# A change to a kernel

A Trainium2 kernel in Tile for eight cores. Each change is traced through the code before it is run; then its result is given, and at the end why.

## The inputs

From the reference program:

~~~python
D_MODEL = 1024
BATCH = 1
SEQ = 512
DEPTH = 1
DEC_BATCH = 1
DEC_SEQ = 512
PAST_LEN = 128
D_POOL = 512
POOL_WINDOWS = (2, 4, 8, 16)
N_POOL_GROUPS = len(POOL_WINDOWS)
POOL_GROUP = D_POOL // N_POOL_GROUPS
D_HYENA = 512
HYENA_ORDER = 2
SHORT_CONV = 3
FILTER_EMB = 33
FILTER_HIDDEN = 64
DECAY_TARGET = 1e-2
FAST_DECAY_PCT = 0.3
SLOW_DECAY_PCT = 1.5
N_BRANCH = 2
D_IN = D_POOL + (HYENA_ORDER + 1) * D_HYENA + N_BRANCH * D_MODEL
PEER_HEADS = 8
PEER_NKEYS = 128
PEER_EXPERTS = PEER_NKEYS * PEER_NKEYS
PEER_DQ = 256
PEER_DHALF = PEER_DQ // 2
PEER_TOPK = 16
TOKEN_BLOCK = 128
EPS = 1e-6
kernel_name = "pool_hyena_peer_gated_encoder"
_drawn_inputs = setup_float32
def setup_float32(seed: int = 0) -> dict:
    key = jax.random.key(0)
    ks = jax.random.split(key, 26)
    f32 = jnp.float32
    nrm = lambda k, shape, scale: jax.random.normal(k, shape, f32) * scale
    L_ = DEPTH
    return {
        "x_prompt": nrm(ks[0], (BATCH, SEQ, D_MODEL), 1.0),
        "x_sample": nrm(ks[1], (DEC_BATCH, DEC_SEQ, D_MODEL), 1.0),
        "norm1_g": 1.0 + nrm(ks[2], (L_, D_MODEL), 0.05),
        "w_in": nrm(ks[3], (L_, D_MODEL, D_IN), D_MODEL ** -0.5),
        "pool_w": nrm(ks[4], (L_, N_POOL_GROUPS, POOL_GROUP, POOL_GROUP), POOL_GROUP ** -0.5),
        "pool_scale": 1.0 + nrm(ks[5], (L_, D_POOL), 0.1),
        "conv_w": nrm(ks[6], (L_, SHORT_CONV, (HYENA_ORDER + 1) * D_HYENA), SHORT_CONV ** -0.5),
        "conv_b": nrm(ks[7], (L_, (HYENA_ORDER + 1) * D_HYENA), 0.01),
        "filt_w1": nrm(ks[8], (L_, FILTER_EMB, FILTER_HIDDEN), FILTER_EMB ** -0.5),
        "filt_b1": nrm(ks[9], (L_, FILTER_HIDDEN), 0.1),
        "filt_f1": 1.0 + nrm(ks[10], (L_, FILTER_HIDDEN), 0.1),
        "filt_w2": nrm(ks[11], (L_, FILTER_HIDDEN, FILTER_HIDDEN), FILTER_HIDDEN ** -0.5),
        "filt_b2": nrm(ks[12], (L_, FILTER_HIDDEN), 0.1),
        "filt_f2": 1.0 + nrm(ks[13], (L_, FILTER_HIDDEN), 0.1),
        "filt_w3": nrm(ks[14], (L_, FILTER_HIDDEN, 2 * D_HYENA), 0.04 * FILTER_HIDDEN ** -0.5),
        "hyena_bias": nrm(ks[15], (L_, D_HYENA), 1.0),
        "w_pool_out": nrm(ks[16], (L_, D_POOL, D_MODEL), D_POOL ** -0.5),
        "w_hyena_out": nrm(ks[17], (L_, D_HYENA, D_MODEL), D_HYENA ** -0.5),
        "w_o": nrm(ks[18], (L_, D_MODEL, D_MODEL), D_MODEL ** -0.5),
        "norm2_g": 1.0 + nrm(ks[19], (L_, D_MODEL), 0.05),
        "peer_wq": nrm(ks[20], (L_, D_MODEL, PEER_HEADS * PEER_DQ), D_MODEL ** -0.5),
        "peer_keys": nrm(ks[21], (L_, PEER_HEADS, 2, PEER_NKEYS, PEER_DHALF), PEER_DHALF ** -0.5),
        "peer_u": nrm(ks[22], (L_, PEER_EXPERTS, D_MODEL), D_MODEL ** -0.5),
        "peer_v": nrm(ks[23], (L_, PEER_EXPERTS, D_MODEL), PEER_TOPK ** -0.5),
        "normf_g": 1.0 + nrm(ks[24], (D_MODEL,), 0.05),
    }
def setup_float32(seed=0):
    import zlib
    import numpy as np
    out = dict(_drawn_inputs(seed))
    spreads = {}
    factors = {'conv_b': 4.427, 'filt_b1': 3.514, 'filt_f1': 5.539, 'filt_b2': 3.551, 'filt_f2': 6.09}
    for name, (base, spread) in spreads.items():
        noise = np.random.default_rng([zlib.crc32(name.encode()), seed]).standard_normal(out[name].shape)
        drawn = base * np.exp(spread * noise) if base else spread * noise
        out[name] = __import__('jax').numpy.asarray(drawn.astype(out[name].dtype))
    for name, factor in factors.items():
        out[name] = (out[name] * factor).astype(out[name].dtype)
    return out
def setup_inputs():
    return {k: jnp.asarray(v).astype(jnp.bfloat16) for k, v in setup_float32(0).items()}
~~~

## The kernel

This version passes the check below. Parts that the changes do not touch are left out, as marked.

~~~python
import math
from contextlib import ExitStack
import ml_dtypes
import numpy as np
import concourse.tile as tile
from concourse import bass, mybir
BF = mybir.dt.bfloat16
F32 = mybir.dt.float32
I32 = mybir.dt.int32
OP = mybir.AluOpType
ACT = mybir.ActivationFunctionType
AX = mybir.AxisListType
GROUP = [list(range(8))]
EPS = 1e-6
DBG = []
def input_shard_spec():
    return {}
def _tables():
    bf = ml_dtypes.bfloat16
    n = np.arange(512)
    ang = np.pi * np.outer(2 * n + 1, 2 * n + 1) / 2048.0
    c4, s4 = np.cos(ang), np.sin(ang)
# ... lines 23 to 45 left out
    return dict(
# ... lines 47 to 52 left out
        iota=np.tile(np.arange(128), (128, 1)).astype(bf),
        iotai=np.tile(np.arange(128), (128, 1)).astype(np.int32),
        selg=np.stack([np.arange(128)[None, :] == 64 + 16 * np.arange(2)[:, None] + p // 8 for p in range(128)]).astype(bf),
        sel=np.stack([np.arange(240) == 112 + p % 16 for p in range(128)]).astype(bf),
    )
def kernel(tc, ins, outs):
    nc = tc.nc
    with ExitStack() as es:
        _body(tc, nc, ins, outs, es)
def _body(tc, nc, ins, outs, es):
    T = {k: nc.inline_tensor(np.ascontiguousarray(v), name="tab_" + k) for k, v in _tables().items()}
    pool = lambda n: es.enter_context(tc.sbuf_pool(name=n, bufs=1))
    misc = pool("misc")
    RA, RB, RC, RE, RF, RP, RU, RM = (pool(n) for n in ("ra", "rb", "rc", "re", "rf", "rp", "ru", "rm"))
    class Bump:
        def __init__(self, p, start=0):
            self.p, self.at = p, start
        def tile(self, shape, dt, name):
            n = int(np.prod(shape[1:])) * (2 if dt == BF else 4)
            t = self.p.tile(shape, dt, name=name, offset=self.at)
            self.at += -(-n // 32) * 32
            return t
# ... lines 75 to 77 left out
    def mm(shape=(128, 512), tag="mm"):
        return psum.tile(list(shape), F32, name=tag, tag=tag, bufs=2)
    def tp(shape=(128, 8, 128)):
        return psum.tile(list(shape), BF, name="tp", tag="tp", bufs=2)
    def dump(name, ap, dt=F32):
        if name in DBG:
            d = nc.dram_tensor(name, list(ap.shape), dt)
            nc.gpsimd.dma_start(out=d[:], in_=ap)
    V = nc.vector
    A = nc.scalar
    PE = nc.tensor
    SP = nc.sync
    ET = mybir.EngineType
    G = nc.gpsimd
    ident = misc.tile([128, 128], BF, name="ident")
    x = RP.tile([128, 4, 1024], BF, name="x", offset=0)
    xT = RP.tile([128, 8, 512], BF, name="xT", offset=8192)
    w4 = RP.tile([128, 8, 4, 128], BF, name="w4", offset=16384)
    cs = RP.tile([128, 2, 4, 512], BF, name="cs", offset=24576)
    Rr = RE.tile([128, 512], F32, name="Rr", offset=14336)
    Dg = RE.tile([128, 4, 128], F32, name="Dg", offset=16384)
    xg = RE.tile([128, 4, 1024], BF, name="xg", offset=18432)
    wg = RE.tile([128, 8, 512], BF, name="wg", offset=26624)
    g1r = RA.tile([128, 1024], BF, name="g1r", offset=8192)
    g2r = RA.tile([128, 1024], BF, name="g2r", offset=10240)
    mctx = ExitStack()
    mctx.enter_context(tc.manual_schedule(engines={ET.PE, ET.Activation, ET.DVE, ET.SP}))
    epst = misc.tile([128, 1], F32, name="epst")
    V.memset(epst[:], EPS)
    wrm = misc.tile([128, 1], F32, name="wrm")
    A.activation(wrm[:], epst[:], ACT.Sin)
    pid2 = A.partition_id()
    wb = C0.tile([128, 128], BF, "wb")
    V.memset(wb[:], 0.0)
    ones = C0.tile([128, 128], F32, "ones")
    V.memset(ones[:], 1.0)
    vr = C0.tile([13, 128], BF, "vr")
    vf = C0.tile([4, 64], BF, "vf")
    zf = RF.tile([33, 2, 512], BF, name="zf", offset=4096)
    fw1 = C0.tile([33, 64], BF, "fw1")
    fw2 = C0.tile([64, 64], BF, "fw2")
    fw3 = C0.tile([64, 3, 128], BF, "fw3")
    SP.dma_start(out=ident[:], in_=T["eye"][:])
    SP.dma_start(out=g1r[:], in_=ins["norm1_g"][0:1, :].to_broadcast([128, 1024]))
    pid = SP.partition_id()
# ... lines 123 to 129 left out
    def load_w4(j, eng=SP, gg=g):
        eng.dma_start(out=w4[:, :, j], in_=w4v[:, :, j, bass.ds(gg, 1), :].rearrange("p k a c -> p k (a c)"))
    for k, nm in enumerate(("filt_f1", "filt_b1", "filt_f2", "filt_b2")):
        A.dma_start(out=vf[k:k + 1], in_=ins[nm][:, :])
    A.dma_start(out=fw1[:], in_=ins["filt_w1"][0])
    load_w4(3, A, g2)
    load_w4(2)
    SP.dma_start(out=zf[:], in_=T["z"][:].rearrange("(b e) t -> e b t", b=2))
    SP.dma_start(out=vr[0:9], in_=ins["conv_w"][0].rearrange("k (j g c) -> (k j) g c", g=4, c=128)[:, bass.ds(g, 1), :].rearrange("j g c -> j (g c)"))
    SP.dma_start(out=vr[9:12], in_=ins["conv_b"][0].rearrange("(j g c) -> j g c", g=4, c=128)[:, bass.ds(g, 1), :].rearrange("j g c -> j (g c)"))
    SP.dma_start(out=vr[12:13], in_=ins["pool_scale"][0].rearrange("(g c) -> g c", c=128)[bass.ds(g, 1), :])
    load_w4(1)
    SP.dma_start(out=fw2[:], in_=ins["filt_w2"][0])
    load_w4(0)
    for ab in range(2):
        SP.dma_start(out=cs[:, ab], in_=T["cs"][:, ab])
    SP.dma_start(out=fw3[:, 0:2], in_=ins["filt_w3"][0].rearrange("h (a g c) -> h a g c", a=2, g=4)[:, :, bass.ds(g, 1), :].rearrange("h a g c -> h a (g c)"))
    dec = RF.tile([128, 4, 128], BF, name="dec", offset=6144)
    SP.dma_start(out=dec[:], in_=T["dec"][bass.ds(g, 1)].rearrange("g p a c -> p (g a) c"))
    ks = RB.tile([128, 2, 4, 512], BF, name="ks", offset=16384)
    for ab in range(2):
        SP.dma_start(out=ks[:, ab], in_=T["ks"][:, ab])
    biasr = C0.tile([128, 128], BF, "biasr")
    SP.dma_start(out=biasr[:], in_=ins["hyena_bias"][0].rearrange("(g c) -> g c", c=128)[bass.ds(g, 1), :].to_broadcast([128, 128]))
    SP.dma_start(out=wg[:], in_=ins["w_in"][0, :, 2048:4096].rearrange("(k p) (g c) -> p k g c", p=128, g=4)[:, :, bass.ds(g, 1), :].rearrange("p k g c -> p k (g c)"))
    band = RF.tile([128, 4, 144], BF, name="band", offset=0)
    SP.dma_start(out=band[:], in_=T["band"][bass.ds(g, 1)].rearrange("g p a c -> p (g a) c"))
    pw = RC.tile([128, 128], BF, name="pw", offset=24576 + 6144)
    SP.dma_start(out=pw[:], in_=ins["pool_w"][0, bass.ds(g, 1)].rearrange("g c d -> (g c) d"))
    xo = misc.tile([128, 1024], BF, name="xo")
    wpo = RB.tile([128, 4, 1024], BF, name="wpo", offset=0)
    who = RB.tile([128, 4, 1024], BF, name="who", offset=8192)
    wo = RB.tile([128, 8, 1024], BF, name="wo", offset=16384)
    keys = RP.tile([128, 16, 128], BF, name="keys", offset=16384)
    SP.dma_start(out=wpo[:], in_=ins["w_pool_out"][0].rearrange("(k p) n -> p k n", p=128))
    SP.dma_start(out=who[:], in_=ins["w_hyena_out"][0].rearrange("(k p) n -> p k n", p=128))
    SP.dma_start(out=keys[:], in_=ins["peer_keys"][0].rearrange("h p (a k) c -> (h p a) k c", k=16))
    SP.dma_start(out=xo[0:64], in_=ins["x_prompt"][0, bass.ds(pid * 64, 64), :])
    SP.dma_start(out=xo[64:128], in_=ins["x_sample"][0, bass.ds(pid * 64, 64), :])
    SP.dma_start(out=g2r[:], in_=ins["norm2_g"][0:1, :].to_broadcast([128, 1024]))
    scratch = nc.dram_tensor("scratch", [4, 8], BF)
    def sp_after(i, ap):
        SP.dma_start(out=scratch[i:i + 1, 0:4], in_=ap)
    ust = {}
    UST = [(RP, 0), (RP, 4096), (RA, 12288), (RU, 0), (RU, 4096), (RP, 0), (RP, 4096), (RA, 12288)]
    def load_u(pr):
        p_, off = UST[pr]
        ust[pr] = u = p_.tile([128, 2, 1024], BF, name=f"ust{pr}", offset=off)
        SP.dma_start(out=u[:], in_=ins["peer_u"][0, bass.ds(pid * 2048 + pr * 256, 256)].rearrange("(i j) d -> j i d", i=2))
    UT = [None] * 16
    def ut_pe(i, tag="tp"):
        p = psum.tile([128, 8, 128], BF, name=tag, tag=tag, bufs=2)
        for k in range(8):
            PE.transpose(p[:, k], ust[i // 2][:, i % 2, k * 128:(k + 1) * 128], ident[:])
        return p
    def ut_ev(i, p, eng):
        UT[i] = RE.tile([128, 8, 128], BF, name=f"ut{i}", offset=i * 2048)
        (A.copy if eng is A else V.tensor_copy)(UT[i][:], p[:])
    mhalf = misc.tile([128, 1], F32, name="mhalf")
    V.memset(mhalf[:], -0.5)
    def rsqrt(out, a, b, r=slice(None)):
        G.tensor_tensor(out, a, b, OP.add)
        G.tensor_tensor(out, out, mhalf[r], OP.pow)
    def ut_block(i, eng):
        ut_ev(i, ut_pe(i), eng)
    def warm(n, t=None):
        p = mm((128, 4, 128))
        for b in range(n):
            PE.matmul(p[:, b % 4], lhsT=(t or wb)[:], rhs=(t or wb)[:], start=True, stop=True)
    ss = misc.tile([128, 4], F32, name="ss")
    rs = misc.tile([128, 4], F32, name="rs")
    def square(tt):
        junk = misc.tile([128, 8, 128], BF, name="junk", tag="junk")
        A.activation(junk[:].rearrange("p a b -> p (a b)"), x[:, tt], ACT.Square, scale=1.0 / 32, accum_out=ss[:, tt:tt + 1])
    def x_T(tt):
        p = tp() if tt < 2 else psum.tile([128, 8, 128], BF, name="mg", tag="mg", bufs=2)
        for k in range(8):
            PE.transpose(p[:, k], xg[:, tt, k * 128:(k + 1) * 128], ident[:])
        (V.tensor_copy if tt % 2 else A.copy)(xT[:, :, tt * 128:(tt + 1) * 128], p[:])
# ... lines 209 to 223 left out
    PU = [C0.tile([128, 514], BF, f"u{j}") for j in range(3)]
# ... lines 225 to 227 left out
    dg = C0.tile([128, 9, 128], BF, "dg")
    kpm = C0.tile([128, 4, 2, 128], BF, "kpm")
    Kr = C0.tile([128, 4, 128], BF, "Kr")
    Ki = C0.tile([128, 4, 128], BF, "Ki")
    bias5 = C0.tile([128, 128], F32, "bias5")
    fc = C0.tile([64, 4], F32, "fc")
    fcol = C0.tile([64, 4], F32, "fcol")
    FT = Bump(RC, C0.at)
    snd = RC.tile([128, 2, 8, 64], BF, name="snd", offset=24576)
    sgs = RC.tile([128, 4, 8, 64], BF, name="sgs", offset=24576 + 2048)
    E0, E1 = Bump(RE, 18432), Bump(RE, 10240)
    cv, pp = {}, {}
    def proj_mm(j, ks=range(8)):
        if 0 in ks:
            pp[j] = mm(tag="mm" if j == 0 else "mu")
        for k in ks:
            PE.matmul(pp[j][:], lhsT=w4[:, k, 1 + j], rhs=xT[:, k], start=(k == 0), stop=(k == 7))
    def proj_ev(j):
        V.tensor_tensor(PU[j][:, 1:513], pp[j][:], Rr[:], OP.mult)
    def conv(j):
        p = mm(tag="mg" if j == 1 else "mm")
        for k in range(3):
            PE.matmul(p[:], lhsT=dg[:, 3 * k + j], rhs=PU[j][:, k:k + 512], start=(k == 0), stop=(k == 2))
        cv[j] = p
    def row_scale(tt):
        rsqrt(rs[:, tt:tt + 1], ss[:, tt:tt + 1], epst[:])
        V.tensor_scalar(Dg[:, tt], ident[:], rs[:, tt:tt + 1], None, OP.mult)
# ... lines 255 to 265 left out
    MAG = float(1.5 * 2 ** 23)
    hc = [FT.tile([64, 512], BF, n) for n in ("hhi", "hlo", "fh2")]
    fu = FT.tile([64, 512], F32, "fu")
    frnd = FT.tile([64, 512], F32, "frnd")
    pf = {}
    def filt_mm(li):
        pf[li] = p = mm(tag="mg")
        if li == 0:
            for b in range(2):
                PE.matmul(p[0:64], lhsT=fw1[:], rhs=zf[:, b], start=(b == 0), stop=(b == 1))
        else:
            PE.matmul(p[0:64], lhsT=fw2[:], rhs=hc[0][:], start=True, stop=False)
            PE.matmul(p[0:64], lhsT=fw2[:], rhs=hc[1][:], start=False, stop=True)
    def filt_u(li):
        V.tensor_scalar(fu[:], pf[li][0:64], fcol[:, 2 * li:2 * li + 1], fcol[:, 2 * li + 1:2 * li + 2], OP.mult, OP.add)
    def filt_r(li):
        V.tensor_scalar(frnd[:], fu[:], MAG, -MAG, OP.add, OP.add)
        V.tensor_tensor(fu[:], fu[:], frnd[:], OP.subtract)
# ... lines 284 to 286 left out
    col = misc.tile([128, 13], F32, name="col")
# ... lines 288 to 298 left out
    xn = RP.tile([128, 8, 512], BF, name="xn", offset=0)
# ... lines 300 to 311 left out
    vb = E0.tile([128, 512], BF, "vb")
    zz = E0.tile([128, 512], BF, "zz")
    x0 = E0.tile([128, 512], BF, "x0")
    zt = E0.tile([128, 4, 128], BF, "zt")
# ... lines 316 to 333 left out
    for ab in range(2):
# ... lines 335 to 338 left out
        zb = E0.tile([128, 4, 128], BF, f"zb{ab}")
# ... lines 340 to 354 left out
    av = E1.tile([128, 4, 128], BF, "av")
    def spec(ft):
        pa = mm((128, 2, 128), tag="mg")
        for ab in range(2):
            for tt in range(4):
                PE.matmul(pa[:, ab], lhsT=ks[:, ab, tt, ft * 128:(ft + 1) * 128], rhs=kpm[:, tt, ab], start=(tt == 0), stop=(tt == 3))
        V.scalar_tensor_tensor(Kr[:, ft], pa[:, 0], 1.0 / 512, bias5[:], OP.mult, OP.add)
        V.tensor_scalar(Ki[:, ft], pa[:, 1], 1.0 / 512, None, OP.mult)
# ... lines 363 to 365 left out
    Yr = E0.tile([128, 4, 128], BF, "Yr")
    Yn = E0.tile([128, 4, 128], BF, "Yn")
    yt = E1.tile([128, 2, 4, 128], BF, "yt")
    pld = E1.tile([128, 512], BF, "pld")
    rcv = [M0.tile([128, 8, 64], BF, name=f"rcv{b}") for b in range(2)]
    sgr = M0.tile([128, 4, 8, 64], BF, name="sgr")
    kT = misc.tile([128, 16, 8, 16], BF, name="kT")
    def key_pe(hf, tag):
        p = psum.tile([128, 8, 128], BF, name=tag, tag=tag, bufs=2)
        for k in range(8):
            PE.transpose(p[:, k], keys[:, hf * 8 + k], ident[:])
        return p
    def key_ev(hf, p):
        A.copy(kT[:, :, :, hf * 8:hf * 8 + 8], p[:].rearrange("p k (l a) -> p l a k", a=8))
    with tc.collective(replica_groups=GROUP, shared_outs=[rcv[0][:], rcv[1][:], sgr[:]], sems=6) as cc:
        s = cc.sems
        def gate(b):
            p = mm(tag="mu")
            for k in range(8):
                PE.matmul(p[:], lhsT=wg[:, k, b * 128:(b + 1) * 128], rhs=xn[:, k], start=(k == 0), stop=(k == 7))
            A.activation(sgs[:, b].rearrange("p s t -> p (s t)"), p[:], ACT.Sigmoid)
            inc = cc.remote_dma_broadcast_einops(sgr[:, b], sgs[:, b], remote_sem=s[b], rearrange="R p S f -> S p R f")
            cc.wait_inc(s[b], inc, acquire=[sgr[:, b]])
# ... lines 389 to 416 left out
        wq = [RC.tile([128, 8, 512], BF, name=f"wq{c}", offset=c * 8192) for c in range(3)]
        def load_wq(c):
            SP.dma_start(out=wq[c][:], in_=ins["peer_wq"][0, :, c * 512:(c + 1) * 512].rearrange("(k p) n -> p k n", p=128))
# ... lines 420 to 433 left out
    xa = [RF.tile([128, 8, 8, 64 - 32 * b], BF, name=f"xa{b}", offset=b * 8192) for b in range(2)]
    xctx = ExitStack()
    xcc = xctx.enter_context(tc.collective(replica_groups=GROUP, shared_outs=[t[:] for t in xa], sems=2))
    wq.append(RC.tile([128, 8, 512], BF, name="wq3", offset=24576))
    load_wq(3)
    mT = M0.tile([128, 8, 128], BF, name="mT")
    sgv = sgr[:].rearrange("p b (s g) t -> p g b s t", s=2)
    mx, px = {}, {}
    for b, w in ((0, wpo), (1, who)):
        for hf in range(2):
            px[hf, b] = p = mm((128, 4, 128), tag=("mm", "mu")[b])
            mx[hf, b] = RA.tile([128, 4, 128], BF, name=f"mxt{hf}{b}", offset=2048 + (hf * 2 + b) * 1024)
# ... lines 446 to 450 left out
    def mul(hf, b, d0, d1):
        V.tensor_tensor(mx[hf, b][:, d0:d1].rearrange("p b (s t) -> p b s t", s=2),
                        px[hf, b][:, d0:d1].rearrange("p b (s t) -> p b s t", s=2), sgv[:, 2 * b + hf, d0:d1], OP.mult)
    def add(hf, d0, d1):
        V.tensor_tensor(mT[:, hf * 4 + d0:hf * 4 + d1], mx[hf, 0][:, d0:d1], mx[hf, 1][:, d0:d1], OP.add)
    mul(0, 0, 0, 3)
# ... lines 457 to 466 left out
    h = misc.tile([128, 1024], F32, name="h")
    hg = RA.tile([128, 1024], F32, name="hg", offset=4096)
    ss2 = misc.tile([128, 2], F32, name="ss2")
# ... lines 470 to 474 left out
    for hf in range(2):
        hs = slice(hf * 512, (hf + 1) * 512)
        V.tensor_tensor(h[:, hs], ph[hf][:], xo[:, hs], OP.add)
        junk = misc.tile([128, 8, 128], BF, name="junk", tag="junk")
# ... lines 479 to 482 left out
    rs2 = misc.tile([128, 1], F32, name="rs2")
    A.activation(rs2[:], ss2[:, 1:2], ACT.Sqrt, bias=ss2[:, 0:1])
    V.reciprocal(rs2[:], rs2[:])
    xno2 = misc.tile([128, 1024], BF, name="xno2", tag="xno")
    xoT2 = misc.tile([128, 8, 128], BF, name="xoT2", tag="xnoT")
# ... lines 488 to 490 left out
    for hf in (1, 0):
        p = psum.tile([128, 8, 128], BF, name="mu", tag="mu", bufs=2)
# ... lines 493 to 506 left out
    gscr = nc.dram_tensor("gscr", [32, 256], I32)
    xscr = nc.dram_tensor("xscr", [32, 8, 1024], BF)
    gp = [misc.tile([128, 2, 16], I32, name=f"gp{c}") for c in range(2)]
    dots = [misc.tile([128, 16], F32, name=f"dots{c}") for c in range(2)]
    gact = [misc.tile([128, 16], F32, name=f"gact{c}") for c in range(2)]
    selg = misc.tile([128, 2, 128], BF, name="selg")
    xbc = [RM.tile([128, 1024], BF, name=f"xbc{c}", offset=c * 2048) for c in range(2)]
    iota = misc.tile([128, 128], BF, name="iota")
    iotai = misc.tile([128, 128], I32, name="iotai")
    sel = misc.tile([128, 240], BF, name="sel")
    nfg = misc.tile([128, 1024], BF, name="nfg")
    SP.dma_start(out=iotai[:], in_=T["iotai"][:])
    hhl = RP.tile([128, 2, 1024], BF, name="hhl", offset=28672)
    hb = misc.tile([128, 1], F32, name="hb")
    V.memset(hb[:], 0.5)
    qT = M1.tile([128, 16, 128], BF, name="qT")
    sc = RA.tile([128, 16, 128], F32, name="sc", offset=0)
    tv = misc.tile([128, 16, 16], F32, name="tv")
    def q_part(c):
        p = mm((128, 4, 128))
        for b in range(4):
            for k in range(8):
                PE.matmul(p[:, b], lhsT=wq[c][:, k, b * 128:(b + 1) * 128], rhs=xoT2[:, k], start=(k == 0), stop=(k == 7))
        A.copy(qT[:, 4 * c:4 * c + 4], p[:])
    def s_part(c):
        p = mm((128, 4, 128), tag="mg")
        for b in range(4):
            PE.matmul(p[:, b], lhsT=qT[:, 4 * c + b], rhs=kT[:, 4 * c + b].rearrange("p a k -> p (a k)"), start=True, stop=True)
        V.scalar_tensor_tensor(sc[:, 4 * c:4 * c + 4].bitcast(I32), p[:].bitcast(I32), -128,
                               iotai[:].unsqueeze(1).to_broadcast([128, 4, 128]), OP.bitwise_and, OP.bitwise_or)
        for l in range(4 * c, 4 * c + 4):
            V.max(out=tv[:, l, 0:8], in_=sc[:, l])
            V.match_replace(out=sc[:, l], in_to_replace=tv[:, l, 0:8], in_values=sc[:, l], imm_value=-3e38)
            V.max(out=tv[:, l, 8:16], in_=sc[:, l])
    pkT = misc.tile([128, 3, 128, 2], BF, name="pkT")
    def picks():
        ti = M1.tile([128, 8, 2, 16], I32, name="ti")
        tvv = tv[:].rearrange("p (h a) r -> p h a r", a=2)
        V.tensor_scalar(ti[:, :, 0], tvv[:, :, 0].bitcast(I32), 127, 7, OP.bitwise_and, OP.logical_shift_left)
        V.tensor_scalar(ti[:, :, 1], tvv[:, :, 1].bitcast(I32), 127, None, OP.bitwise_and)
        dv = M1.tile([128, 8, 2, 16], F32, name="dv")
        V.tensor_tensor(dv[:], tvv, tvv[:, :, :, 0:1].to_broadcast([128, 8, 2, 16]), OP.subtract)
        V.tensor_scalar(dv[:, :, 0], dv[:, :, 0], -0.5, None, OP.add)
        cd = M1.tile([128, 8, 54], F32, name="cd")
        ci = M1.tile([128, 8, 54], I32, name="ci")
        o = 0
        for (r0, nr, ns) in ((0, 1, 16), (1, 1, 8), (2, 2, 5), (4, 4, 3), (8, 8, 1)):
            n = nr * ns
            sh = [128, 8, nr, ns]
            V.tensor_tensor(cd[:, :, o:o + n].rearrange("p h (r s) -> p h r s", s=ns),
                            dv[:, :, 0, r0:r0 + nr].unsqueeze(3).to_broadcast(sh),
                            dv[:, :, 1, 0:ns].unsqueeze(2).to_broadcast(sh), OP.add)
            V.tensor_tensor(ci[:, :, o:o + n].rearrange("p h (r s) -> p h r s", s=ns),
                            ti[:, :, 0, r0:r0 + nr].unsqueeze(3).to_broadcast(sh),
                            ti[:, :, 1, 0:ns].unsqueeze(2).to_broadcast(sh), OP.bitwise_or)
            o += n
        V.scalar_tensor_tensor(cd[:].bitcast(I32), cd[:].bitcast(I32), -16384, ci[:], OP.bitwise_and, OP.bitwise_or)
        bs = M1.tile([128, 8, 16], F32, name="bs")
        for hh in range(8):
            V.max(out=bs[:, hh, 0:8], in_=cd[:, hh])
            V.match_replace(out=cd[:, hh], in_to_replace=bs[:, hh, 0:8], in_values=cd[:, hh], imm_value=-3e38)
            V.max(out=bs[:, hh, 8:16], in_=cd[:, hh])
        pki = M1.tile([128, 3, 128], I32, name="pki")
        bsi = bs[:].rearrange("p h r -> p (h r)").bitcast(I32)
        V.tensor_scalar(pki[:, 0], bsi, 7, 127, OP.logical_shift_right, OP.bitwise_and)
        V.tensor_scalar(pki[:, 1], bsi, 127, None, OP.bitwise_and)
        V.tensor_scalar(pki[:, 2], bsi, -16384, None, OP.bitwise_and)
        gi = M1.tile([128, 8, 2, 16], I32, name="gi")
        rg = slice(64, 96)
        V.tensor_scalar(gi[rg, :, 0], bs[rg].bitcast(I32), 16383, None, OP.bitwise_and)
        pk = M1.tile([128, 3, 128], BF, name="pk")
        V.tensor_copy(pk[:, 0:2], pki[:, 0:2])
        ex = M1.tile([128, 8, 16], F32, name="ex")
        A.activation(ex[:].rearrange("p h r -> p (h r)"), pki[:, 2].bitcast(F32), ACT.Exp, bias=hb[:])
        for i in (13, 14):
            ut_block(i, V)
        es_ = misc.tile([128, 8], F32, name="es_")
        V.tensor_reduce(es_[:], ex[:], AX.X, OP.add)
        V.reciprocal(es_[:], es_[:])
        V.tensor_tensor(pk[:, 2].rearrange("p (h r) -> p h r", h=8), ex[:], es_[:].unsqueeze(2).to_broadcast([128, 8, 16]), OP.mult)
        V.tensor_tensor(gi[rg, :, 1].bitcast(F32), ex[rg], es_[rg].unsqueeze(2).to_broadcast([32, 8, 16]), OP.mult)
        SP.dma_start(out=gscr[:], in_=gi[rg].rearrange("t h a k -> t (h a k)"))
        for c in range(2):
            SP.dma_start(out=gp[c][:], in_=gscr[16 * c:16 * c + 16].rearrange("t (h a k) -> (t h) a k", h=8, a=2))
        return pk
    def picks_T(pk):
        p = tp((128, 3, 128))
        for b in range(3):
            PE.transpose(p[:, b], pk[:, b], ident[:])
        V.tensor_copy(pkT[:], p[:].unsqueeze(3).to_broadcast([128, 3, 128, 2]))
    H = [None] * 16
    def u_half(i, hf):
        if hf == 0:
            H[i] = RE.tile([128, 768], BF, name=f"h{i}", offset=((i + 16) % 17) * 2048)
        p = mm(tag="mu")
        w = (512, 256)[hf]
        for k in range(8):
            PE.matmul(p[:, 0:w], lhsT=UT[i][:, k], rhs=xa[hf][:, :, k].rearrange("p s (q t) -> p q s t", t=16),
                      start=(k == 0), stop=(k == 7))
        A.activation(H[i][:, hf * 512:hf * 512 + w], p[:, 0:w], ACT.Gelu_apprx_tanh)
    Gs = [RA.tile([128, 8, 16, 32], BF, name=f"gs{b}", offset=(b % 2) * 8192) for b in range(3)]
    Gr = [RB.tile([128, 8, 16, 32], BF, name=f"gr{b}", offset=(b + b // 2) * 8192) for b in range(3)]
    iob = iota[:].rearrange("p (a b) -> p a b", b=2).unsqueeze(1)
    NT = 16
    DQ = [0, 1, 2, 3, 6, 7]
    OHs = {}
    def oh(c):
        sh = [128, NT, 64, 2]
        oj = RP.tile(sh, BF, name=f"oj{c}", offset=(c % 2) * 8192)
        oi = RP.tile(sh, BF, name=f"oi{c}", offset=(c % 2) * 8192 + 4096)
        tk = slice(DQ[c] * NT, (DQ[c] + 1) * NT)
        V.tensor_tensor(oj[:], iob.to_broadcast(sh), pkT[:, 1, tk].unsqueeze(2).to_broadcast(sh), OP.is_equal)
        V.tensor_tensor(oi[:], iob.to_broadcast(sh), pkT[:, 0, tk].unsqueeze(2).to_broadcast(sh), OP.is_equal)
        V.tensor_tensor(oi[:], oi[:], pkT[:, 2, tk].unsqueeze(2).to_broadcast(sh), OP.mult)
        OHs[c] = (oj, oi)
    def g_mm(c):
        oj, oi = OHs[c]
        for t4 in range(NT // 4):
            p = mm((128, 4, 128), tag=("mg", "mm")[t4 % 2])
            for b in range(4):
                t = t4 * 4 + b
                PE.matmul(p[:, b], lhsT=oj[:, t].rearrange("p a b -> p (a b)"), rhs=oi[:, t].rearrange("p a b -> p (a b)"), start=True, stop=True)
            tok = c * NT + t4 * 4
            gdst = Gs[tok // 32][:].rearrange("p s i t -> p (s i) t")[:, :, tok % 32:tok % 32 + 4]
            A.copy(gdst, p[:].rearrange("p t e -> p e t"))
    def a_mul(i, b):
        hv = H[i][:, b * 256:(b + 1) * 256].rearrange("p (q s t) -> p q s t", q=2, s=8)
        V.tensor_tensor(hv, hv, Gr[b][:, :, i].rearrange("p s (q t) -> p q s t", q=2), OP.mult)
    mctx.close()
    mctx = ExitStack()
    mctx.enter_context(tc.manual_schedule(engines={ET.PE, ET.Activation, ET.DVE, ET.Pool, ET.SP}))
    free = [(RP, 20480 + 2048 * j) for j in range(4)] + [(RB, 16384 + 2048 * j) for j in range(4)] + [(RM, 4096 + 2048 * j) for j in range(3)]
    queue = [(t, c, k) for t in "uv" for c in range(2) for k in range(16)]
    rowt = {}
    pend = [[], []]
    def gather():
        free.extend(pend.pop(0))
        pend.append([])
        while queue and free:
            t, c, k = key = queue.pop(0)
            p_, off = slot = free.pop(0)
            r = p_.tile([128, 1024], BF, name=f"g{t}{c}_{k}", offset=off)
            G.indirect_dma_start(out=r[:], out_offset=None, in_=ins["peer_" + t][0],
                                 in_offset=bass.IndirectOffsetOnAxis(ap=gp[c][:, 0, k:k + 1], axis=0))
            rowt[key] = (r, slot)
    accq = []
    left = [16, 16]
    def acc_done(c, k, slot):
        pend[-1].append(slot)
        left[c] -= 1
        if left[c] == 0:
            A.activation(gact[c][:], dots[c][:], ACT.Gelu_apprx_tanh)
            V.tensor_tensor(gact[c][:], gact[c][:], gp[c][:, 1].bitcast(F32), OP.mult)
    def dot(c, k, eng=A):
        r, slot = rowt["u", c, k]
        if eng is V:
            V.scalar_tensor_tensor(r[:], r[:], 1.0, xbc[c][:], OP.mult, OP.mult, accum_out=dots[c][:, k:k + 1])
            acc_done(c, k, slot)
        else:
            V.tensor_tensor(r[:], r[:], xbc[c][:], OP.mult)
            accq.append((c, k))
    def accs(n):
        for _ in range(n):
            c, k = accq.pop(0)
            r, slot = rowt["u", c, k]
            junk = misc.tile([128, 8, 128], BF, name="junk", tag="junk")
            A.activation(junk[:].rearrange("p a b -> p (a b)"), r[:], ACT.Copy, accum_out=dots[c][:, k:k + 1])
            acc_done(c, k, slot)
    udo = [(c, k) for c in range(2) for k in range(16)]
    vsc = [(c, k) for c in range(2) for k in range(16)]
    vad = list(vsc)
    def dotn(n, eng=A):
        for _ in range(n):
            dot(*udo.pop(0), eng)
    def scales(n):
        for _ in range(n):
            if vsc:
                c, k = vsc.pop(0)
                r = rowt["v", c, k][0]
                if k % 4 == 0:
                    V.tensor_scalar(r[:], r[:], gact[c][:, k:k + 1], None, OP.mult)
                else:
                    A.activation(r[:], r[:], ACT.Copy, scale=gact[c][:, k:k + 1])
    def adds(n):
        for _ in range(n):
            c, k = vad.pop(0)
            b = 1
            while k & b:
                lo = rowt["v", c, (k - b) & -(2 * b)][0]
                hi, slot = rowt["v", c, (k & -(2 * b)) + b]
                V.tensor_tensor(lo[:], lo[:], hi[:], OP.add)
                pend[-1].append(slot)
                b *= 2
    def vwork(n):
        for _ in range(n):
            scales(1)
            adds(1)
    Vt = RC.tile([128, 16, 1024], BF, name="Vt", offset=0)
    with tc.collective(replica_groups=GROUP, shared_outs=[t[:] for t in Gr], sems=4) as cc:
        s = cc.sems
        q_part(0)
        sp_after(3, qT[0:1, 0, 0:4])
        load_u(2)
        load_u(3)
# ... lines 711 to 715 left out
        SP.dma_start(out=iota[:], in_=T["iota"][:])
        SP.dma_start(out=sel[:], in_=T["sel"][:])
        SP.dma_start(out=selg[:], in_=T["selg"][:])
        SP.dma_start(out=xscr[:], in_=xno2[64:96].unsqueeze(1).to_broadcast([32, 8, 1024]))
        for c in range(2):
            SP.dma_start(out=xbc[c][:], in_=xscr[16 * c:16 * c + 16].rearrange("t h d -> (t h) d"))
        SP.dma_start(out=nfg[:], in_=ins["normf_g"][:].rearrange("(a n) -> a n", a=1).to_broadcast([128, 1024]))
        q_part(2)
        s_part(1)
        q_part(3)
        s_part(2)
        halves = [(i, hf) for i in range(16) for hf in range(2)]
        u_half(*halves[0])
        s_part(3)
        pk = None
        GN = [16, 18, 19, 22, 24, 26]
        for n in range(1, 32):
            u_half(*halves[n])
            if n > 12:
                gather()
            if 1 <= n <= 9 or n == 12:
                ut_block(3 + n, A)
            if n == 2:
                load_u(7)
                for i in range(0, 16, 2):
                    SP.dma_start(out=Vt[:, i:i + 2], in_=ins["peer_v"][0, bass.ds(pid * 2048 + i * 128, 256)].rearrange("(i j) d -> j i d", i=2))
            if n == 10:
                pk = picks()
                gather()
            if n == 12:
                picks_T(pk)
                oh(0)
                oh(1)
            if n in (21, 23, 25, 27, 28, 29, 30, 31) and accq:
                accs(1)
            if n in GN:
                c = GN.index(n)
                if 0 < c < 5:
                    oh(c + 1)
                g_mm(c)
                if c % 2:
                    b = c // 2
                    inc = cc.remote_dma_broadcast_einops(Gr[b][:], Gs[b][:], remote_sem=s[b], rearrange="R p S i t -> S p R i t")
                    cc.wait_inc(s[b], inc, acquire=[Gr[b][:]])
                if c == 3:
                    free += [(RA, 8192 + 2048 * j) for j in range(4)]
                if c == 5:
                    free += [(RP, 8192 + 2048 * j) for j in range(4)]
                if 1 <= c < 5:
                    dotn((2, 2, 2, 3)[c - 1])
            if n in (27, 28, 29, 30):
                dotn(1, V)
                if n > 28:
                    dotn(1)
                for i in range(4 * (n - 27), 4 * (n - 27) + 4):
                    if i < 14:
                        a_mul(i, 0)
        dotn(1, V)
        for i in range(14, 16):
            a_mul(i, 0)
        free += [(RB, 2048 * j) for j in range(4)]
    G.tensor_copy(hhl[:, 0], h[:])
    G.tensor_tensor(hhl[:, 1], h[:], hhl[:, 0], OP.subtract)
    prc = {q: RP.tile([128, 1024], BF, name=f"prc{q}", offset=(q if q < 4 else q + 2) * 2048) for q in DQ}
    fin = [RF.tile([128, 1024], BF, name=f"fin{q}", offset=q * 2048) for q in range(8)]
    ss3 = misc.tile([128, 4, 2], F32, name="ss3")
    pts = {}
    rows = [outs[q // 4][0].rearrange("(r q a) f -> q r a f", q=4, a=16)[q % 4] for q in range(8)]
    with tc.collective(replica_groups=GROUP, shared_outs=[p_[:] for p_ in list(prc.values()) + fin], sems=18) as cc:
        s = cc.sems
        def v_half(q, hf):
            if hf == 0:
                pts[q] = RU.tile([128, 1024], BF, name=f"pt{q}", offset=(q % 2) * 4096)
            pt = pts[q]
            hs = slice(hf * 512, (hf + 1) * 512)
            p = mm(tag="mu")
            for i in range(16):
                PE.matmul(p[:], lhsT=H[i][:, DQ.index(q) * 128:DQ.index(q) * 128 + 128], rhs=Vt[:, i, hs], start=(i == 0), stop=(i == 15))
            A.copy(pt[:, hs], p[:])
            if q == 7:
                inc = cc.remote_dma_broadcast_einops(prc[q][:, hs], pt[:, hs], remote_sem=s[7 + hf], rearrange="R (S a) f -> S (R a) f")
                cc.wait_inc(s[7 + hf], inc, acquire=[prc[q][:, hs]])
            elif hf:
                inc = cc.remote_dma_broadcast_einops(prc[q][:], pt[:], remote_sem=s[q], rearrange="R (S a) f -> S (R a) f")
                cc.wait_inc(s[q], inc, acquire=[prc[q][:]])
        yos = {}
        sums = {}
        def new_yo(j):
            yos[j] = RU.tile([128, 1024], BF, name=f"yo{j}", offset=2048 + (j % 2) * 4096)
            return yos[j]
        def root(j, r):
            A.activation(ss3[r, j, 1:2], ss3[r, j, 0:1], ACT.Sqrt, bias=epst[r])
        def scale_rows(j, r, hh):
            V.scalar_tensor_tensor(new_yo(j)[r], hh, ss3[r, j, 1:2], nfg[r], OP.mult, OP.mult)
        def pair(j):
            r = slice(32 * j, 32 * j + 32)
            sums[j] = t = RA.tile([128, 2, 1024], F32, name=f"sum{j}", offset=0)
            for hf in range(2):
                hs = slice(hf * 512, (hf + 1) * 512)
                p = mm()
                for c in range(2):
                    if j == 2:
                        PE.matmul(p[:], lhsT=selg[:, c], rhs=rowt["v", c, 0][0][:, hs], start=(c == 0), stop=(c == 1))
                    else:
                        q = 2 * j + c
                        PE.matmul(p[:], lhsT=sel[:, 112 - 16 * q:240 - 16 * q], rhs=prc[q][:, hs], start=(c == 0), stop=(c == 1))
                V.tensor_tensor(t[r, 0, hs], p[r], h[r, hs], OP.add)
        def pair_norm(j):
            r = slice(32 * j, 32 * j + 32)
            A.activation(sums[j][r, 1], sums[j][r, 0], ACT.Square, scale=1.0 / 32, accum_out=ss3[r, j, 0:1])
            root(j, r)
            V.reciprocal(ss3[r, j, 1:2], ss3[r, j, 1:2])
        def send_rows(q, j, r):
            inc = cc.remote_dma_broadcast_einops(fin[q][:], yos[j][r], remote_sem=s[9 + q], repeat="R a f -> S (R a) f")
            cc.wait_inc(s[9 + q], inc, acquire=[fin[q][:]])
        def send_pair(j):
            r = slice(32 * j, 32 * j + 32)
            scale_rows(j, r, sums[j][r, 0])
            for q in (2 * j, 2 * j + 1):
                send_rows(q, j, slice(q * 16, q * 16 + 16))
        def store(*qs):
            for q in qs:
                SP.dma_start(out=rows[q], in_=fin[q][:])
        def finish(j):
            pair(j)
            pair_norm(j)
            send_pair(j)
            store(2 * j, 2 * j + 1)
        v_half(0, 0)
        gather()
        accs(len(accq))
        dotn(3)
        dotn(1, V)
        v_half(0, 1)
        gather()
        accs(len(accq))
        dotn(3)
        dotn(2, V)
        v_half(1, 0)
        gather()
        accs(len(accq))
        dotn(3)
        dotn(2, V)
        for i in range(8):
            a_mul(i, 1)
        v_half(1, 1)
        gather()
        accs(len(accq))
        dotn(len(udo), V)
        for i in range(8, 16):
            a_mul(i, 1)
        scales(4)
        v_half(2, 0)
        free += [(RB, 8192 + 2048 * j) for j in range(4)]
        gather()
        vwork(3)
        finish(0)
        v_half(2, 1)
        gather()
        vwork(4)
        v_half(3, 0)
        gather()
        vwork(3)
        for i in range(8):
            a_mul(i, 2)
        v_half(3, 1)
        gather()
        vwork(3)
        for i in range(8, 16):
            a_mul(i, 2)
        v_half(6, 0)
        free += [(RB, 24576 + 2048 * j) for j in range(4)]
        gather()
        vwork(3)
        finish(1)
        v_half(6, 1)
        gather()
        vwork(16)
        v_half(7, 0)
        r6 = slice(96, 112)
        hh6 = RP.tile([128, 1024], F32, name="hh6", offset=20480)
        p6 = []
        for hf in range(2):
            hs = slice(hf * 512, (hf + 1) * 512)
            p = mm()
            PE.matmul(p[:], lhsT=sel[:, 16:144], rhs=prc[6][:, hs], start=True, stop=True)
            p6.append(p)
        for hf in range(2):
            hs = slice(hf * 512, (hf + 1) * 512)
            V.tensor_tensor(hh6[r6, hs], p6[hf][r6], h[r6, hs], OP.add)
        junk = misc.tile([128, 8, 128], BF, name="junk", tag="junk")
        A.activation(junk[r6].rearrange("p a b -> p (a b)"), hh6[r6], ACT.Square, scale=1.0 / 32, accum_out=ss3[r6, 3, 0:1])
        root(3, r6)
        V.reciprocal(ss3[r6, 3, 1:2], ss3[r6, 3, 1:2])
        scale_rows(3, r6, hh6[r6])
        v_half(7, 1)
        finish(2)
        send_rows(6, 3, r6)
        sp_after(1, pts[7][0:1, 512:516])
        store(6)
        cols = [slice(0, 512), slice(512, 768), slice(768, 1024)]
        p7 = [mm(tag="mg"), mm(tag="mg"), mm()]
        ss7 = misc.tile([16, 6], F32, name="ss7")
        hn = RP.tile([16, 1024], F32, name="hn", offset=24576)
        yo7 = RB.tile([16, 1024], BF, name="yo7", offset=0)
# ... lines 921 to 926 left out
        def sq7(n):
            w = cols[n].stop - cols[n].start
            junk = misc.tile([128, 8, 128], BF, name="junk", tag="junk")
            A.activation(junk[0:16, 0:w // 128].rearrange("p a b -> p (a b)"), p7[n][0:16, 0:w], ACT.Square, scale=1.0 / 32, accum_out=ss7[:, n:n + 1])
        def hn7(n):
            V.tensor_tensor(hn[:, cols[n]], p7[n][0:16, 0:cols[n].stop - cols[n].start], nfg[0:16, cols[n]], OP.mult)
        sq7(0)
        hn7(0)
        V.tensor_scalar(ss7[:, 3:4], ss7[:, 0:1], EPS, None, OP.add)
        sq7(1)
        hn7(2)
        sq7(2)
        hn7(1)
        V.tensor_tensor(ss7[:, 3:4], ss7[:, 3:4], ss7[:, 1:2], OP.add)
        A.activation(ss7[:, 4:5], ss7[:, 2:3], ACT.Sqrt, bias=ss7[:, 3:4])
        V.reciprocal(ss7[:, 4:5], ss7[:, 4:5])
# ... lines 943 to 951 left out
~~~

## The check

Each version is built for the chip and then run in the instruction-level simulator with its race detector on. The run must end, and the outputs must be finite and agree with the reference within bounds. A version can fail by a data race, a semaphore race, a deadlock, NaN or inf, wrong values, a read of memory that it has not written, or a refusal by the build. The simulator fills memory that was never written with NaN and refuses most reads of bytes that still belong to an earlier tile. Tile gives a tile its slot at its first write; tiles of one tag take their slots in the order in which the code first writes them, while other ready work may be reordered; a deadlock over slots is found when the kernel is built.

## Change 1, to the kernel above

~~~diff
--- before.py
+++ after.py
@@ -167,7 +167,7 @@
     SP.dma_start(out=xo[0:64], in_=ins["x_prompt"][0, bass.ds(pid * 64, 64), :])
     SP.dma_start(out=xo[64:128], in_=ins["x_sample"][0, bass.ds(pid * 64, 64), :])
     SP.dma_start(out=g2r[:], in_=ins["norm2_g"][0:1, :].to_broadcast([128, 1024]))
-    scratch = nc.dram_tensor("scratch", [4, 8], BF)
+    scratch = nc.dram_tensor("scratch", [8, 8], BF)
     def sp_after(i, ap):
         SP.dma_start(out=scratch[i:i + 1, 0:4], in_=ap)
     ust = {}
@@ -534,9 +534,12 @@
             PE.matmul(p[:, b], lhsT=qT[:, 4 * c + b], rhs=kT[:, 4 * c + b].rearrange("p a k -> p (a k)"), start=True, stop=True)
         V.scalar_tensor_tensor(sc[:, 4 * c:4 * c + 4].bitcast(I32), p[:].bitcast(I32), -128,
                                iotai[:].unsqueeze(1).to_broadcast([128, 4, 128]), OP.bitwise_and, OP.bitwise_or)
-        for l in range(4 * c, 4 * c + 4):
+        ls = range(4 * c, 4 * c + 4)
+        for l in ls:
             V.max(out=tv[:, l, 0:8], in_=sc[:, l])
+        for l in ls:
             V.match_replace(out=sc[:, l], in_to_replace=tv[:, l, 0:8], in_values=sc[:, l], imm_value=-3e38)
+        for l in ls:
             V.max(out=tv[:, l, 8:16], in_=sc[:, l])
     pkT = misc.tile([128, 3, 128, 2], BF, name="pkT")
     def picks():
@@ -564,7 +567,9 @@
         bs = M1.tile([128, 8, 16], F32, name="bs")
         for hh in range(8):
             V.max(out=bs[:, hh, 0:8], in_=cd[:, hh])
+        for hh in range(8):
             V.match_replace(out=cd[:, hh], in_to_replace=bs[:, hh, 0:8], in_values=cd[:, hh], imm_value=-3e38)
+        for hh in range(8):
             V.max(out=bs[:, hh, 8:16], in_=cd[:, hh])
         pki = M1.tile([128, 3, 128], I32, name="pki")
         bsi = bs[:].rearrange("p h r -> p (h r)").bitcast(I32)
@@ -578,7 +583,7 @@
         V.tensor_copy(pk[:, 0:2], pki[:, 0:2])
         ex = M1.tile([128, 8, 16], F32, name="ex")
         A.activation(ex[:].rearrange("p h r -> p (h r)"), pki[:, 2].bitcast(F32), ACT.Exp, bias=hb[:])
-        for i in (13, 14):
+        for i in (11, 12):
             ut_block(i, V)
         es_ = misc.tile([128, 8], F32, name="es_")
         V.tensor_reduce(es_[:], ex[:], AX.X, OP.add)
@@ -635,7 +640,7 @@
     mctx.close()
     mctx = ExitStack()
     mctx.enter_context(tc.manual_schedule(engines={ET.PE, ET.Activation, ET.DVE, ET.Pool, ET.SP}))
-    free = [(RP, 20480 + 2048 * j) for j in range(4)] + [(RB, 16384 + 2048 * j) for j in range(4)] + [(RM, 4096 + 2048 * j) for j in range(3)]
+    free = [(RP, 20480 + 2048 * j) for j in range(4)] + [(RB, 16384 + 2048 * j) for j in range(4)] + [(RU, 2048 * j) for j in range(4)] + [(RF, 12288 + 2048 * j) for j in range(2)] + [(RM, 4096 + 2048 * j) for j in range(3)]
     queue = [(t, c, k) for t in "uv" for c in range(2) for k in range(16)]
     rowt = {}
     pend = [[], []]
@@ -652,11 +657,11 @@
     accq = []
     left = [16, 16]
     def acc_done(c, k, slot):
-        pend[-1].append(slot)
+        if slot[0] not in (RU, RF):
+            pend[-1].append(slot)
         left[c] -= 1
         if left[c] == 0:
             A.activation(gact[c][:], dots[c][:], ACT.Gelu_apprx_tanh)
-            V.tensor_tensor(gact[c][:], gact[c][:], gp[c][:, 1].bitcast(F32), OP.mult)
     def dot(c, k, eng=A):
         r, slot = rowt["u", c, k]
         if eng is V:
@@ -683,20 +688,29 @@
             if vsc:
                 c, k = vsc.pop(0)
                 r = rowt["v", c, k][0]
-                if k % 4 == 0:
+                if k == 0:
+                    V.tensor_tensor(gact[c][:], gact[c][:], gp[c][:, 1].bitcast(F32), OP.mult)
+                if k % (4 if c else 2) == 0:
                     V.tensor_scalar(r[:], r[:], gact[c][:, k:k + 1], None, OP.mult)
                 else:
                     A.activation(r[:], r[:], ACT.Copy, scale=gact[c][:, k:k + 1])
+    late = []
+    def add_pair(c, k, b):
+        lo = rowt["v", c, (k - b) & -(2 * b)][0]
+        hi, slot = rowt["v", c, (k & -(2 * b)) + b]
+        V.tensor_tensor(lo[:], lo[:], hi[:], OP.add)
+        pend[-1].append(slot)
+        if k & (2 * b):
+            late.append((c, k, 2 * b))
     def adds(n):
         for _ in range(n):
-            c, k = vad.pop(0)
-            b = 1
-            while k & b:
-                lo = rowt["v", c, (k - b) & -(2 * b)][0]
-                hi, slot = rowt["v", c, (k & -(2 * b)) + b]
-                V.tensor_tensor(lo[:], lo[:], hi[:], OP.add)
-                pend[-1].append(slot)
-                b *= 2
+            c, k = vad.pop(0) if vad else (0, 0)
+            prev = late[:]
+            late.clear()
+            if k & 1:
+                add_pair(c, k, 1)
+            for a in prev:
+                add_pair(*a)
     def vwork(n):
         for _ in range(n):
             scales(1)
@@ -724,34 +738,38 @@
         s_part(1)
         q_part(3)
         s_part(2)
+        def load_v(a, b):
+            for i in range(a, b, 2):
+                SP.dma_start(out=Vt[:, i:i + 2], in_=ins["peer_v"][0, bass.ds(pid * 2048 + i * 128, 256)].rearrange("(i j) d -> j i d", i=2))
         halves = [(i, hf) for i in range(16) for hf in range(2)]
         u_half(*halves[0])
         s_part(3)
         pk = None
-        GN = [16, 18, 19, 22, 24, 26]
+        GN = {13: 0, 14: 1, 16: 2, 20: 3, 23: 4, 28: 5}
+        OHN = {10: (0, 1), 13: (2,), 16: (3,), 20: (4,), 24: (5,)}
+        DOT = {13: "A", 14: "AA", 15: "A", 16: "A", 17: "AA", 18: "A", 19: "A", 20: "AA", 21: "V", 22: "AA", 24: "V", 25: "A", 26: "V", 27: "A", 28: "V", 29: "A", 30: "V", 31: "A"}
         for n in range(1, 32):
             u_half(*halves[n])
-            if n > 12:
+            if n > 10:
                 gather()
-            if 1 <= n <= 9 or n == 12:
+            if 1 <= n <= 7 or 10 <= n <= 12:
                 ut_block(3 + n, A)
             if n == 2:
                 load_u(7)
-                for i in range(0, 16, 2):
-                    SP.dma_start(out=Vt[:, i:i + 2], in_=ins["peer_v"][0, bass.ds(pid * 2048 + i * 128, 256)].rearrange("(i j) d -> j i d", i=2))
+                load_v(0, 4)
+            if n == 8:
+                pk = picks()
+                load_v(4, 8)
+                gather()
             if n == 10:
-                pk = picks()
-                gather()
-            if n == 12:
                 picks_T(pk)
-                oh(0)
-                oh(1)
-            if n in (21, 23, 25, 27, 28, 29, 30, 31) and accq:
+            if n in (13, 17):
+                sp_after(4 + n // 16, H[n // 2 - 1][0:1, 0:4])
+                load_v(*((8, 12) if n == 13 else (12, 16)))
+            if n >= 16 and accq:
                 accs(1)
             if n in GN:
-                c = GN.index(n)
-                if 0 < c < 5:
-                    oh(c + 1)
+                c = GN[n]
                 g_mm(c)
                 if c % 2:
                     b = c // 2
@@ -761,16 +779,14 @@
                     free += [(RA, 8192 + 2048 * j) for j in range(4)]
                 if c == 5:
                     free += [(RP, 8192 + 2048 * j) for j in range(4)]
-                if 1 <= c < 5:
-                    dotn((2, 2, 2, 3)[c - 1])
-            if n in (27, 28, 29, 30):
-                dotn(1, V)
-                if n > 28:
-                    dotn(1)
-                for i in range(4 * (n - 27), 4 * (n - 27) + 4):
-                    if i < 14:
+            for c in OHN.get(n, ()):
+                oh(c)
+            for e in DOT.get(n, ""):
+                dotn(1, A if e == "A" else V)
+            if n >= 21:
+                for i in range(14):
+                    if 21 + i * 10 // 14 == n:
                         a_mul(i, 0)
-        dotn(1, V)
         for i in range(14, 16):
             a_mul(i, 0)
         free += [(RB, 2048 * j) for j in range(4)]
@@ -820,11 +836,6 @@
                         q = 2 * j + c
                         PE.matmul(p[:], lhsT=sel[:, 112 - 16 * q:240 - 16 * q], rhs=prc[q][:, hs], start=(c == 0), stop=(c == 1))
                 V.tensor_tensor(t[r, 0, hs], p[r], h[r, hs], OP.add)
-        def pair_norm(j):
-            r = slice(32 * j, 32 * j + 32)
-            A.activation(sums[j][r, 1], sums[j][r, 0], ACT.Square, scale=1.0 / 32, accum_out=ss3[r, j, 0:1])
-            root(j, r)
-            V.reciprocal(ss3[r, j, 1:2], ss3[r, j, 1:2])
         def send_rows(q, j, r):
             inc = cc.remote_dma_broadcast_einops(fin[q][:], yos[j][r], remote_sem=s[9 + q], repeat="R a f -> S (R a) f")
             cc.wait_inc(s[9 + q], inc, acquire=[fin[q][:]])
@@ -836,62 +847,69 @@
         def store(*qs):
             for q in qs:
                 SP.dma_start(out=rows[q], in_=fin[q][:])
-        def finish(j):
+        def finish_a(j):
+            r = slice(32 * j, 32 * j + 32)
             pair(j)
-            pair_norm(j)
+            A.activation(sums[j][r, 1], sums[j][r, 0], ACT.Square, scale=1.0 / 32, accum_out=ss3[r, j, 0:1])
+            root(j, r)
+        def finish_b(j):
+            r = slice(32 * j, 32 * j + 32)
+            V.reciprocal(ss3[r, j, 1:2], ss3[r, j, 1:2])
             send_pair(j)
             store(2 * j, 2 * j + 1)
+        def a_muls(b, i0=0, i1=16):
+            for i in range(i0, i1):
+                a_mul(i, b)
+        accs(len(accq))
         v_half(0, 0)
         gather()
-        accs(len(accq))
         dotn(3)
         dotn(1, V)
+        accs(len(accq))
         v_half(0, 1)
         gather()
+        dotn(3)
+        dotn(1, V)
         accs(len(accq))
-        dotn(3)
-        dotn(2, V)
         v_half(1, 0)
         gather()
+        dotn(len(udo) - 2)
+        dotn(len(udo), V)
+        a_muls(1)
         accs(len(accq))
-        dotn(3)
-        dotn(2, V)
-        for i in range(8):
-            a_mul(i, 1)
+        scales(5)
         v_half(1, 1)
         gather()
-        accs(len(accq))
-        dotn(len(udo), V)
-        for i in range(8, 16):
-            a_mul(i, 1)
-        scales(4)
+        free += [(RB, 8192 + 2048 * j) for j in range(4)]
+        vwork(7)
         v_half(2, 0)
-        free += [(RB, 8192 + 2048 * j) for j in range(4)]
         gather()
-        vwork(3)
-        finish(0)
+        vwork(5)
         v_half(2, 1)
         gather()
-        vwork(4)
+        vwork(1)
+        finish_a(0)
+        vwork(3)
         v_half(3, 0)
         gather()
         vwork(3)
-        for i in range(8):
-            a_mul(i, 2)
+        finish_b(0)
+        a_muls(2, 0, 8)
         v_half(3, 1)
         gather()
-        vwork(3)
-        for i in range(8, 16):
-            a_mul(i, 2)
+        a_muls(2, 8, 16)
+        vwork(4)
         v_half(6, 0)
         free += [(RB, 24576 + 2048 * j) for j in range(4)]
         gather()
-        vwork(3)
-        finish(1)
+        vwork(5)
         v_half(6, 1)
         gather()
-        vwork(16)
+        vwork(1)
+        finish_a(1)
+        vwork(10)
         v_half(7, 0)
+        finish_a(2)
         r6 = slice(96, 112)
         hh6 = RP.tile([128, 1024], F32, name="hh6", offset=20480)
         p6 = []
@@ -906,10 +924,11 @@
         junk = misc.tile([128, 8, 128], BF, name="junk", tag="junk")
         A.activation(junk[r6].rearrange("p a b -> p (a b)"), hh6[r6], ACT.Square, scale=1.0 / 32, accum_out=ss3[r6, 3, 0:1])
         root(3, r6)
+        finish_b(1)
         V.reciprocal(ss3[r6, 3, 1:2], ss3[r6, 3, 1:2])
+        finish_b(2)
         scale_rows(3, r6, hh6[r6])
         v_half(7, 1)
-        finish(2)
         send_rows(6, 3, r6)
         sp_after(1, pts[7][0:1, 512:516])
         store(6)
~~~

### Trace

1. The hunks, in order.
 - `scratch` grows from 4 rows to 8.
 - `s_part` and `picks`: the `max`/`match_replace`/`max` triples become three loops, over `tv`, `sc`, `bs`, `cd`.
 - `picks` transposes UT blocks 11 and 12 instead of 13 and 14.
 - `free` gains four RU slots (0 to 8192) and two RF slots (12288, 14336). `acc_done` does not recycle them, and the `gact` multiply leaves it.
 - `scales` does that multiply at `k == 0`. `adds` now delays the upper levels of the tree through `late`.
 - The main loop: `load_v` in pieces, `sp_after(4..5, ...)`, new schedules `GN`, `OHN`, `DOT`, picks at n=8, a_mul spread over n=21..30.
 - The tail: `finish` is split into `finish_a` and `finish_b`, dots, vwork and a_mul are moved, and `finish_a(2)` comes before `finish_b(1)`.

2. Top-k loops. Rows `l` are disjoint in `sc` and `tv`, and each row still sees max, replace, max in that order. The same holds for `hh` in `cd` and `bs`. Values are unchanged.

3. Scratch and SP. At n=13 the index is `4 + 13 // 16` = 4 with H[5] (halves written at n=10, 11). At n=17 it is 5 with H[7] (n=14, 15). Both rows lie inside 8, and the reads precede `a_mul(5,0)` and `a_mul(7,0)`. `load_v` covers 0-4, 4-8, 8-12, 12-16, so all of Vt is loaded before `v_half(0,0)`.

4. UT blocks. n=1..7 gives blocks 4..10, picks at n=8 gives 11 and 12, n=10..12 gives 13, 14, 15. Block i is needed at n=2i, so 11 at n=22 and 15 at n=30 are in time. Does `oh(0)`, at RP 0..8192, overwrite `ust5`/`ust6` too early? Block 13, the last reader of ust6, is transposed at n=10, ahead of `oh(0)`, which stands at the end of n=10.

5. One-hot tiles. The order is oh(0), oh(1) at 10; g0 at 13 then oh(2); g1 at 14; g2 at 16 then oh(3); g3 at 20 then oh(4); g4 at 23; oh(5) at 24; g5 at 28. Each `oh(c)` follows `g_mm(c-2)`, whose tiles share its RP offsets, and precedes `g_mm(c)`.

6. New row slots. The gather at n=8 hands out 17 slots: RP to u0 rows 0-3, RB to 4-7, RU to 8-11, RF to 12-13, RM to 14, 15 and u1_0. RU held ust3 and ust4 (blocks 6-9, transposed at n=3..6). RF 12288 lies past `xa[1]`, which ends at 8192 + 4096. Later RF 12288..16384 becomes fin[6] and fin[7], and RU becomes `pt`/`yo`. Are the rows finished by then? Dots total 1, 3, 4, 5, 7, 8, 9, 11 after n=13..20, then 12 (V, row 11) at 21 and 14 at 22. One acc a step from n=16 reaches row 10 at n=26, row 12 at 27 and row 13 at 28. All RU and RF rows are therefore dead before the last collective opens.

7. Are rows gathered before use? A slot released at step n returns at n+2. u1_1..u1_3 come at n=18..20. Four RA slots freed after g3 give u1_4..u1_7 at 21, with u1_8 in the returned slot; u1_9..u1_12 follow at 22..25, u1_13 at 26, u1_14 at 28, and u1_15 with v0_0..v0_2 at 29. v0_3 and v0_4 arrive at 30 and 31. Dots reach only u1_5 by n=31.

8. Tail gathers. The first gives v0_5..10, the second v0_11..12, the third v0_13..15 and v1_0, the fourth v1_1..4, the fifth v1_5..10, the sixth v1_11..14, the seventh v1_15. `scales(5)` uses v0_0..4, the first `vwork(7)` reaches v0_11, and the next `vwork(5)` reaches v1_0. No row is used before its gather. `left[1]` reaches zero at u1_15, ahead of the scale of (1,0), so `gact[1]` is written before its multiply at `k == 0`.

9. The delayed tree. k=3 adds 2+3 and queues (3,2); k=4 then adds row 2 into row 0. k=7 adds 6+7, k=8 adds 6 into 4, k=9 adds 4 into 0. For k=15: 15 into 14, then 14 into 12, 12 into 8, 8 into 0 on the next three calls. That needs 32 + 3 = 35 calls; the vworks give 7+5+1+3+3+4+5+1+10 = 39. Calls after `vad` is empty use (0, 0), for which `k & 1` is false. The sums are complete before `finish_a(2)`.

10. a_mul timing. `21 + i * 10 // 14` gives i=0, 1 at 21 and i=13 at 30, all after n=2i. `a_muls(1)` precedes `v_half(2,0)`, and both halves of `a_muls(2)` precede `v_half(6,0)`. RB ranges are freed only after their Gr is consumed.

11. The split finish. `pair` holds `sums[j] = t = RA.tile([128, 2, 1024], F32, name=f"sum{j}", offset=0)`. Every j takes 8192 bytes per partition at RA 0. The new order of calls is:
 - `finish_a(1)`: writes sum1 at partitions 32..63;
 - `v_half(7, 0)` and then `finish_a(2)`: `V.tensor_tensor(t[r, 0, hs], p[r], h[r, hs], OP.add)` is the first write of sum2;
 - `finish_b(1)`: `scale_rows(j, r, sums[j][r, 0])` reads sum1 on the Vector engine.
 Is sum1 still needed when sum2 takes its bytes? Yes: the read in `finish_b(1)` comes after `root(3, r6)`, later than the write of `finish_a(2)`.

12. Do disjoint partitions save it? Row ranges 32..63 and 64..95 do not meet, so the written data itself would not collide. But both tiles are declared over all 128 partitions at the same offset, and a tile is placed and released as a whole, its release depending on all its accessors. sum2 takes its slot at its first write and must wait for sum1's release.

13. Can the scheduler reorder out of this? `tc.manual_schedule(engines={ET.PE, ET.Activation, ET.DVE, ET.Pool, ET.SP})` fixes the Vector order, and the Trainium skill's PSUM page gives that engine's queue as strict FIFO. The pair(2) add on Vector waits for sum1's release; that release waits for scale_rows(1) on Vector, which stands behind the pair(2) add. The cycle closes on one engine. In the code before the change, `finish(1)` held both the write and the last read before `finish(2)` began.

14. The other pairs. sum0 is last read in `finish_b(0)`, ahead of `finish_a(1)`, so it is clear. yo1 and yo3 share RU 6144, but yo1 is sent in `finish_b(1)` before yo3's first write. hh6 at RP 20480 is written after `finish_a(2)` has read the rows. None of these adds a cycle.

15. Weighing. Row slots, dot counts, the tree and the one-hot order close. sum1 and sum2, live together at RA offset 0, form a slot cycle that holds on every schedule and should be found at build time, before any read of replaced bytes could occur in the simulator. A stale-tile refusal (G) is the second possibility, if the builder lets sum2 in without waiting. The forecast is a deadlock over the slot.

Verdict before the run: it deadlocks (chance of passing: 5 in 100).

### Result

The version deadlocked.

~~~text
concourse.bass_interp.DeadlockException: Deadlock detected!
Tile sum2_2618 (needed by I-2622, InstTensorTensor from kernel.py::838) is waiting for a slot of tag 'offset=0 bytes=8192 bufs=1 align_bytes=32' of pool 'ra' (bufs=1); all of that tag's slots are held by sum1_2581.
Tile mm_2630 (needed by I-2631, InstMatmult from kernel.py::919) is waiting for a slot of tag 'mm' (without tag= or offset=, a tile's tag is its name) of pool 'ps' (bufs=2); all of that tag's slots are held by mm_2619, mm_2623.
If the tiles on a line above must be live at the same time, raise bufs= for their tag or give some of them another tag.
If tiles on the same bytes must be live at the same time, give one of them other bytes, for example with offset= or a larger ring window.
Core 0, ins I-2626, InstTensorTensor from kernel.py::838 deadlocked waiting for instruction I-2622, InstTensorTensor from kernel.py::838 to start in instruction I-2626
Core 0, ins I-2627, InstActivation from kernel.py::853 deadlocked waiting for instruction I-2622, InstTensorTensor from kernel.py::838 to complete in instruction I-2627
Core 0, ins I-2627, InstActivation from kernel.py::853 deadlocked waiting for instruction I-2626, InstTensorTensor from kernel.py::838 to complete in instruction I-2627
Core 0, ins I-2628, InstActivation from kernel.py::823 deadlocked waiting for instruction I-2627, InstActivation from kernel.py::853 to complete in instruction I-2628
Core 0, ins I-2633, InstMatmult from kernel.py::919 deadlocked waiting for instruction I-2631, InstMatmult from kernel.py::919 to start in instruction I-2633
Core 0, ins I-2634, InstTensorTensor from kernel.py::923 deadlocked waiting for instruction I-2631, InstMatmult from kernel.py::919 to complete in instruction I-2634
Core 0, ins I-2634, InstTensorTensor from kernel.py::923 deadlocked waiting for instruction I-2626, InstTensorTensor from kernel.py::838 to start in instruction I-2634
[cut]
~~~

## Trying a fix

Steps 11 to 13 found it: sum2_2618 is the tile that I-2622 needs, and sum1_2581 holds the `ra` slot, 8192 bytes at offset 0. The waits on mm_2630 follow from it. As long as both sums keep these bytes, `finish_b(1)` must precede `finish_a(2)`, which stays ahead of hh6.

~~~diff
--- before.py
+++ after.py
@@ -910,4 +910,5 @@
         vwork(10)
         v_half(7, 0)
+        finish_b(1)
         finish_a(2)
         r6 = slice(96, 112)
@@ -925,5 +926,4 @@
         A.activation(junk[r6].rearrange("p a b -> p (a b)"), hh6[r6], ACT.Square, scale=1.0 / 32, accum_out=ss3[r6, 3, 0:1])
         root(3, r6)
-        finish_b(1)
         V.reciprocal(ss3[r6, 3, 1:2], ss3[r6, 3, 1:2])
         finish_b(2)
~~~

The last read of sum1, in `scale_rows`, now precedes the first write of sum2 on Vector, so that wait can end. No new tile or byte is used: yo1 at RU 6144 still precedes yo3, and rows at RP 20480 are still read before hh6. The root of pair 1 already stands earlier on Scalar. Left is the risk of a second fault hidden in the moved gathers or in the new RU and RF rows; the order as counted favours a pass. Chance of passing: 85 in 100.

The patched version passed the check.

The pass confirms that nothing else behind this deadlock fails the check; the patched version was not run on a chip. The patch cures the fault, since sum1 is last read before sum2 is first written. It gives up only the placing of pair 1's reciprocal, scaling, sends and stores behind `finish_a(2)` and the r6 block up to `root(3, r6)`. `vwork(10)` and `v_half(7, 0)` still separate the two halves of pair 1, and no other pair needs mending.

## Why change 1 failed

A tile placed by offset waits at its first write for the last use of an earlier tile on the same bytes, whichever partitions each use touches. Before the change each `finish(j)` wrote and last read its sum before the next `finish` began.

The build stops while the instructions are being ordered, so no program exists and nothing reaches a chip.

The trace in hindsight. The forecast was right, by the right cause: steps 11 to 13 decided it.

Step 7 holds on a recount: `DOT` has 18 entries, four of them double, so 22 dots, and they reach u1_5 by n=31.

Step 8 holds as well: the first tail gather finds the four RB slots freed after the last `a_mul(i, 0)` and the two slots released at n=30 (u1_1 by its acc, u1_4 by its Vector dot), six in all, which gives v0_5..10.

The result settles step 15's doubt between a deadlock and a stale-tile refusal. The patched version, which keeps those schedules, supports the closed steps in the simulator only.

To carry over. When a block that writes and last reads a fixed-offset tile is split, and the next block's first half is issued between the halves under a manual schedule, check whether the two tiles share bytes, even if they use disjoint partitions. If they do, the later tile's first write waits for the earlier tile's last use, and it deadlocks where that use is queued behind the write or depends on it.
